# A change to a kernel

A Trainium2 kernel in Tile for eight cores. Each change is traced through the code before it is run; then its result is given, and at the end why.

## The inputs

From the reference program:

~~~python
D_MODEL = 1024
BATCH = 1
SEQ = 512
DEPTH = 2
N_MIXERS = 2
N_NSA_LAYERS = (DEPTH + 1) // 2
N_DIFF_LAYERS = DEPTH // 2
EPS = 1e-6
ROPE_THETA = 500000.0
ROT_FRACTION_DIV = 4
D_FF = 4 * D_MODEL
NEG_INF = -1e30
BIG = 1e9
NSA_HEAD_DIM = 64
NSA_HEADS = D_MODEL // NSA_HEAD_DIM
NSA_KV_GROUPS = 4
NSA_HPG = NSA_HEADS // NSA_KV_GROUPS
CMP_BLOCK = 32
CMP_STRIDE = 16
CMP_HIDDEN = 4 * NSA_HEAD_DIM
SLC_BLOCK = 64
SLC_TOPK = 16
WINDOW = 512
NSA_Q_BLOCK = 32
NSA_KV_WIDTH = NSA_KV_GROUPS * NSA_HEAD_DIM
NSA_IN_SPLITS = [NSA_HEADS * NSA_HEAD_DIM] + [NSA_KV_WIDTH] * 6 + [NSA_HEADS * 3]
NSA_IN_WIDTH = sum(NSA_IN_SPLITS)
DIFF_HEAD_DIM = 64
DIFF_HEADS = D_MODEL // (2 * DIFF_HEAD_DIM)
DIFF_IN_WIDTH = 3 * D_MODEL
ATTN_Q_BLOCK = 128
kernel_name = "hybrid_nsa_diffattn_sqrelu"
_drawn_inputs = setup_float32
def setup_float32(seed: int = 0) -> dict:
    key = jax.random.key(0)
    ks = list(jax.random.split(key, 24))
    nrm = lambda k, shape, s: jax.random.normal(k, shape, jnp.float32) * s
    LA, LB, hd = N_NSA_LAYERS, N_DIFF_LAYERS, NSA_HEAD_DIM
    return {
        "x": nrm(ks[0], (BATCH, SEQ, D_MODEL), 1.0),
        "attn_norm_g": 1.0 + nrm(ks[1], (DEPTH, D_MODEL), 0.02),
        "mlp_norm_g": 1.0 + nrm(ks[2], (DEPTH, D_MODEL), 0.02),
        "nsa_w_in": nrm(ks[3], (LA, D_MODEL, NSA_IN_WIDTH), D_MODEL ** -0.5),
        "nsa_ck_pos": nrm(ks[4], (LA, CMP_BLOCK, hd), 0.1),
        "nsa_ck_w1": nrm(ks[5], (LA, CMP_BLOCK * hd, CMP_HIDDEN), (CMP_BLOCK * hd) ** -0.5),
        "nsa_ck_w2": nrm(ks[6], (LA, CMP_HIDDEN, hd), CMP_HIDDEN ** -0.5),
        "nsa_cv_pos": nrm(ks[7], (LA, CMP_BLOCK, hd), 0.1),
        "nsa_cv_w1": nrm(ks[8], (LA, CMP_BLOCK * hd, CMP_HIDDEN), (CMP_BLOCK * hd) ** -0.5),
        "nsa_cv_w2": nrm(ks[9], (LA, CMP_HIDDEN, hd), CMP_HIDDEN ** -0.5),
        "nsa_w_out": nrm(ks[10], (LA, D_MODEL, D_MODEL), D_MODEL ** -0.5),
        "diff_w_in": nrm(ks[11], (LB, D_MODEL, DIFF_IN_WIDTH), D_MODEL ** -0.5),
        "diff_lq1": nrm(ks[12], (LB, DIFF_HEAD_DIM), 0.1),
        "diff_lk1": nrm(ks[13], (LB, DIFF_HEAD_DIM), 0.1),
        "diff_lq2": nrm(ks[14], (LB, DIFF_HEAD_DIM), 0.1),
        "diff_lk2": nrm(ks[15], (LB, DIFF_HEAD_DIM), 0.1),
        "diff_subln_g": 1.0 + nrm(ks[16], (LB, 2 * DIFF_HEAD_DIM), 0.02),
        "diff_w_out": nrm(ks[17], (LB, D_MODEL, D_MODEL), D_MODEL ** -0.5),
        "mlp_w_up": nrm(ks[18], (DEPTH, D_MODEL, D_FF), D_MODEL ** -0.5),
        "mlp_w_down": nrm(ks[19], (DEPTH, D_FF, D_MODEL), D_FF ** -0.5),
        "final_norm_g": 1.0 + nrm(ks[20], (D_MODEL,), 0.02),
    }
def setup_float32(seed=0):
    import zlib
    import numpy as np
    out = dict(_drawn_inputs(seed))
    spreads = {}
    factors = {'attn_norm_g': 4.751,
     'nsa_ck_pos': 8.0,
     'diff_lq1': 2.945,
     'diff_lq2': 200.0,
     'diff_lk2': 2.707,
     'diff_subln_g': 78.694,
     'final_norm_g': 25.757}
    for name, (base, spread) in spreads.items():
        noise = np.random.default_rng([zlib.crc32(name.encode()), seed]).standard_normal(out[name].shape)
        drawn = base * np.exp(spread * noise) if base else spread * noise
        out[name] = __import__('jax').numpy.asarray(drawn.astype(out[name].dtype))
    for name, factor in factors.items():
        out[name] = (out[name] * factor).astype(out[name].dtype)
    return out
def setup_inputs():
    return {k: jnp.asarray(v).astype(jnp.bfloat16) for k, v in setup_float32(0).items()}
~~~

## The kernel

This version passes the check below.

~~~python
import math
import numpy as np
import ml_dtypes
from concourse import mybir, bass
from concourse.kernels.custom_comms.mesh import tile_mesh_allgather_device, tile_mesh_alltoall_device
AF = mybir.ActivationFunctionType
ALU = mybir.AluOpType
AX = mybir.AxisListType
BF = mybir.dt.bfloat16
F32 = mybir.dt.float32
F16 = mybir.dt.float16
G8 = [list(range(8))]
EPS = 1e-6
P = 128
NCMP = 31
LINIT = 0.8 - 0.6 * math.exp(-0.3 * 1)
def input_shard_spec():
    ax = ("core_a", "core_b", "hbm")
    return {"mlp_w_up": (None, None, ax), "mlp_w_down": (None, ax, None)}
def _rope_np(pos):
    inv = 1.0 / (500000.0 ** (np.arange(0, 16, 2, dtype=np.float32) / 16))
    ang = pos.astype(np.float32)[:, None] * inv[None, :].astype(np.float32)
    return np.cos(ang).T, np.sin(ang).T
def _tables(pos):
    c, s = _rope_np(pos)
    n = len(pos)
    C = np.ones((128, n), np.float32)
    S = np.zeros((128, n), np.float32)
    for b in (0, 64):
        C[b:b + 8] = c
        C[b + 8:b + 16] = c
        S[b:b + 8] = s
        S[b + 8:b + 16] = s
    return C, S
def _consts():
    I = np.eye(128, dtype=np.float32)
    Rm = np.zeros((128, 128), np.float32)
    for b in (0, 64):
        for i in range(8):
            Rm[b + i + 8, b + i] = -1.0
            Rm[b + i, b + i + 8] = 1.0
    def dup(M, lo):
        o = np.zeros((128, 128), np.float32)
        blk = M[lo:lo + 64, lo:lo + 64]
        o[lo:lo + 64, 0:64] = blk
        o[lo:lo + 64, 64:128] = blk
        return o
    ones = np.ones((128, 128), np.float32)
    k = np.arange(128)
    maskq = np.where(k[None, :] > k[:, None], -1e30, 0.0)
    maskT = maskq.T.copy()
    t = np.arange(512)
    n = np.arange(NCMP)
    ok = (16 * n[None, :] + 31) <= t[:, None]
    cm = np.where(ok, 0.0, -1e29).astype(np.float32)
    cmq = np.zeros((128, 4, 32), np.float32)
    for q in range(4):
        cmq[:, q, :NCMP] = cm[q * 128:(q + 1) * 128]
    cmT = np.zeros((128, 512), np.float32)
    cmT[:NCMP] = np.where(ok, 0.0, -1e30).T
    cmT[64:64 + NCMP] = cmT[:NCMP]
    C, S = _tables(np.arange(512))
    Cc, Sc = _tables(np.arange(NCMP) * 16 + 31)
    pad = np.zeros((128, 1), np.float32)
    parts = [
        ("I", I), ("R", Rm), ("DIs", dup(I, 0)), ("DRs", dup(Rm, 0)), ("DIw", dup(I, 64)), ("DRw", dup(Rm, 64)),
        ("ones", ones), ("maskq", maskq), ("NI", -I), ("maskT", maskT),
        ("cmq", cmq.reshape(128, -1)), ("cmT", cmT), ("C", C), ("S", S),
        ("Cc", np.concatenate([Cc, pad], 1)), ("Sc", np.concatenate([Sc, pad], 1)),
    ]
    h16 = ("I", "R", "DIs", "DRs", "DIw", "DRw", "C", "S", "Cc", "Sc")
    d = dict(parts)
    b16 = ("I", "maskq", "maskT", "ones", "NI", "cmq", "cmT")
    return [[(k, d[k]) for k in h16], [(k, d[k]) for k in b16]]
def kernel(tc, ins, outs):
    nc = tc.nc
    out = outs[0]
    parts = _consts()
    tabs = []
    for ti, (pl, npd) in enumerate(zip(parts, (np.float16, ml_dtypes.bfloat16))):
        offs, o = {}, 0
        for nm, a in pl:
            offs[nm] = (o, a.shape[1])
            o += a.shape[1]
        tabs.append((offs, o, nc.inline_tensor(np.concatenate([a for _, a in pl], 1).astype(npd), name=f"ktab{ti}")))
    import contextlib
    es = contextlib.ExitStack()
    with es:
        cp = es.enter_context(tc.sbuf_pool(name="cp", bufs=1))
        wp = es.enter_context(tc.sbuf_pool(name="wp", bufs=1))
        ap = es.enter_context(tc.sbuf_pool(name="ap", bufs=1))
        tp = es.enter_context(tc.sbuf_pool(name="tp", bufs=2))
        ps = es.enter_context(tc.psum_pool(name="ps", bufs=1))
        def mm(shape, dt=F32):
            return ps.tile(shape, dt, name="mm", tag="mm", bufs=4)
        def sc():
            return ps.tile([P, 512], F32, name="sc", tag="sc", bufs=4)
        ET = mybir.EngineType
        es.enter_context(tc.manual_schedule(engines={ET.PE, ET.Activation, ET.DVE, ET.SP}))
        nc.scalar.preload_act_table_set("natural_log_exp_and_others")
        pid = nc.sync.partition_id()
        grp = nc.sync.snap(pid // 2)
        x = ins["x"]
        xo = cp.tile([64, 1024], BF, name="xo")
        nc.sync.dma_start(out=xo[:], in_=x[0].rearrange("(c t) f -> c t f", c=2)[:, bass.ds(pid * 32, 32), :])
        csts = [cp.tile([P, tabs[ti][1]], dt, name=f"cst{ti}") for ti, dt in ((0, F16), (1, BF))]
        gbc = wp.tile([64, 1024], BF, name="gbc")
        nc.scalar.dma_start(out=gbc[:], in_=ins["attn_norm_g"][0:1, :].to_broadcast([64, 1024]))
        csplit = 6 * 128
        nc.scalar.dma_start(out=csts[0][:, 0:csplit], in_=tabs[0][2][:, 0:csplit])
        def K(nm, ti=1):
            o, w = tabs[ti][0][nm]
            return csts[ti][:, o:o + w]
        def H(nm):
            return K(nm, 0)
        w_in = ins["nsa_w_in"][0].rearrange("(k p) c -> p k c", p=P)
        wq = wp.tile([P, 8, 128], BF, name="wq")
        wkv = wp.tile([P, 8, 3, 128], BF, name="wkv")
        wg = wp.tile([P, 8, 6], BF, name="wg")
        nc.sync.dma_start(out=wq[:], in_=w_in[:, :, bass.ds(pid * 128, 128)])
        place = [(0, 0), (0, 1), (1, 0), (2, 0), (1, 1), (2, 1)]
        def load_kv(i):
            s_, h_ = place[i]
            nc.sync.dma_start(out=wkv[:, :, s_, h_ * 64:(h_ + 1) * 64],
                              in_=w_in[:, :, bass.ds(grp * 64 + (1024 + 256 * i), 64)])
        load_kv(2)
        load_kv(4)
        nc.sync.dma_start(out=csts[0][:, csplit:], in_=tabs[0][2][:, csplit:])
        csplit1 = 5 * 128
        gb = cp.tile([P, 5, 8], F32, name="gb")
        gnat = cp.tile([5, 1024], BF, name="gnat")
        posn = cp.tile([32, 128], BF, name="posn")
        w1 = wp.tile([P, 32, 256], BF, name="w1", tag="w1")
        w2k = wp.tile([P, 2, 2, 64], BF, name="w2k")
        w2v = wp.tile([P, 2, 64], BF, name="w2v")
        def loads_b():
            load_kv(3)
            load_kv(5)
            load_kv(0)
            load_kv(1)
            nc.sync.dma_start(out=posn[:, 0:64], in_=ins["nsa_ck_pos"][0])
            nc.sync.dma_start(out=posn[:, 64:128], in_=ins["nsa_cv_pos"][0])
            nc.sync.dma_start(out=wg[:], in_=w_in[:, :, bass.ds(pid * 6 + 2560, 6)])
            nc.sync.dma_start(out=csts[1][:, 0:csplit1], in_=tabs[1][2][:, 0:csplit1])
            nc.sync.dma_start(out=w1[0:64], in_=ins["nsa_ck_w1"][0].rearrange("(j d) h -> d j h", d=64))
            nc.sync.dma_start(out=w1[64:128], in_=ins["nsa_cv_w1"][0].rearrange("(j d) h -> d j h", d=64))
            for dd in range(2):
                nc.sync.dma_start(out=w2k[:, :, dd, :], in_=ins["nsa_ck_w2"][0].rearrange("(a p) d -> p a d", p=P))
            nc.sync.dma_start(out=w2v[:], in_=ins["nsa_cv_w2"][0].rearrange("(a p) d -> p a d", p=P))
            nc.sync.dma_start(out=csts[1][:, csplit1:], in_=tabs[1][2][:, csplit1:])
            nc.sync.dma_start(out=gnat[0:2, :], in_=ins["attn_norm_g"][:, :])
            nc.sync.dma_start(out=gnat[2:4, :], in_=ins["mlp_norm_g"][:, :])
            nc.sync.dma_start(out=gnat[4:5, :], in_=ins["final_norm_g"][:].rearrange("(o f) -> o f", o=1))
        queued = []
        def bg_load(dst, src):
            i_ = nc.sync.dma_start(out=dst, in_=src)
            if len(queued) >= 2:
                tc.add_manual_dep(i_.ins, queued[-2].ins.name, mybir.DependencyInfo(mybir.DependencyClass.Sync, mybir.DependencyReason.SCHED_ONLY),
                                  reason="bounded outstanding loads")
            queued.append(i_)
        def bg_loads():
            for h in range(4):
                load_o(0, h)
            for h in range(2):
                load_up(0, h)
            for h in range(2):
                load_dn(0, h)
            for i in range(3):
                bg_load(wd[:, :, i, :], dw[:, :, bass.ds(pid * 128 + 1024 * i, 128)])
            for h in range(4):
                load_o(1, h)
            for h in range(2):
                load_up(1, h)
            for h in range(2):
                load_dn(1, h)
        def load_lam():
            for i, nm in enumerate(("diff_lq1", "diff_lk1", "diff_lq2", "diff_lk2")):
                nc.sync.dma_start(out=lv[:, i, :], in_=ins[nm][0:1, :].to_broadcast([P, 64]))
            nc.sync.dma_start(out=gsub[:], in_=ins["diff_subln_g"][0].rearrange("(p o) -> p o", o=1))
        def load_after(ap, src):
            nc.vector.tensor_copy(ap, src)
        wo, wup, wdn = [], [], []
        for l in range(2):
            wo.append(wp.tile([P, 8, 1024], BF, name=f"wo{l}", tag="w1" if l else "wo0"))
            wup.append(wp.tile([P, 8, 512], BF, name=f"wup{l}"))
            wdn.append(wp.tile([P, 4, 1024], BF, name=f"wdn{l}"))
        wd = wp.tile([P, 8, 3, 128], BF, name="wd")
        def load_o(l, h):
            src = ins["nsa_w_out" if l == 0 else "diff_w_out"][0].rearrange("(k p) c -> p k c", p=P)
            ks = slice(h * 2, h * 2 + 2)
            bg_load(wo[l][:, ks], src[:, ks])
        def load_up(l, h):
            ks = slice(h * 4, h * 4 + 4)
            bg_load(wup[l][:, ks], ins["mlp_w_up"][l].rearrange("(k p) c -> p k c", p=P)[:, ks])
        def load_dn(l, h):
            ks = slice(h * 2, h * 2 + 2)
            bg_load(wdn[l][:, ks], ins["mlp_w_down"][l].rearrange("(k p) c -> p k c", p=P)[:, ks])
        dw = ins["diff_w_in"][0].rearrange("(k p) c -> p k c", p=P)
        lv = cp.tile([P, 4, 64], BF, name="lv")
        gsub = cp.tile([P, 1], BF, name="gsub")
        I = K("I")
        I16 = H("I")
        ones = K("ones")
        NI = K("NI")
        cmq = K("cmq").rearrange("p (q n) -> p q n", q=4)
        zz = cp.tile([P, 512], BF, name="zz")
        nc.vector.memset(zz[:], 0.0)
        def warm(n):
            w_ = mm([P, 512])
            for i in range(n):
                nc.tensor.matmul(w_[:], zz[:, 0:128], zz[:], start=True, stop=True)
        epst = cp.tile([P, 1], F32, name="epst")
        nc.vector.memset(epst[:], EPS)
        qT = ap.tile([P, 512], F16, name="qT")
        ksT = ap.tile([P, 512], F16, name="ksT")
        kwT = ap.tile([P, 512], F16, name="kwT")
        kvp = [ap.tile([P, 32, 16], F16, name=f"kvp{i}") for i in range(2)]
        vsb = ap.tile([P, 4, 2, 65], F16, name="vsb")
        nc.gpsimd.memset(vsb[:], 1.0)
        esg = ap.tile([P, 4, 6], F32, name="esg")
        kcT = ap.tile([P, 32], F16, name="kcT")
        vcs = ap.tile([32, 65], F16, name="vcs")
        nc.gpsimd.memset(vcs[:], 1.0)
        qT1 = ap.tile([P, 512], F16, name="qT1")
        kT1 = ap.tile([P, 512], F16, name="kT1")
        v1 = ap.tile([P, 4, 129], F16, name="v1")
        nc.gpsimd.memset(v1[:], 1.0)
        posT = cp.tile([P, 32], BF, name="posT")
        def rstd_of(dst, ss, n, eps):
            l_ = tp.tile(list(dst.shape), F32, name="lnv")
            nc.scalar.activation(l_[:], ss, AF.Ln, bias=eps, scale=1.0 / n)
            nc.scalar.activation(dst, l_[:], AF.Exp, scale=-0.5)
        def a2a(c, src, dst):
            tile_mesh_alltoall_device(tc, dst, src, replica_groups=G8, stream=f"s{c}")
        def ag(c, src, dst):
            tile_mesh_allgather_device(tc, dst, src, "R p f -> S p R f", replica_groups=G8, stream=f"s{c}")
        ha0 = []
        def stage0():
            warm(16)
            ss = tp.tile([64, 1], F32, name="ss0", bufs=1)
            junk = tp.tile([64, 1024], BF, name="junk", bufs=1)
            nc.scalar.activation(junk[:], xo[:], AF.Square, accum_out=ss[:])
            r = tp.tile([64, 1], F32, name="r0", bufs=1)
            rstd_of(r[:], ss[:], 1024, epst[0:64])
            hn = tp.tile([64, 1024], F16, name="hn", bufs=1)
            nc.vector.scalar_tensor_tensor(hn[:], xo[:], r[:], gbc[:], ALU.mult, ALU.mult)
            pt = mm([P, 8, 64], F16)
            for ft in range(8):
                nc.tensor.transpose(pt[:, ft, :], hn[:, ft * 128:(ft + 1) * 128], I16[0:64, 0:64])
            warm(12)
            for c in range(2):
                hs = tp.tile([P, 8, 32], F16, name=f"hs{c}", bufs=1)
                eng = nc.vector.tensor_copy if c == 0 else nc.scalar.copy
                eng(hs[:], pt[:, :, c * 32:(c + 1) * 32])
                h_ = ap.tile([P, 8, 256], F16, name=f"hx{c}", tag=f"rx{c}", bufs=2)
                ag(c, hs[:].rearrange("p f t -> p (f t)"), h_[:])
                ha0.append(h_)
            h1 = hs[0:1].rearrange("p f t -> p (f t)")
            for dst, n in ((wkv[0:1, 0, 2, :], 128), (wkv[0:1, 0, 0, :], 128), (wg[0:1, 0, 0:1], 1), (posn[0:1, :], 128),
                           (csts[1][0:1, csplit1 - 1:csplit1 + 1], 2), (w2k[0:1, 0, :, 0], 2), (w2v[0:1, 0, 0:1], 1)):
                load_after(dst, h1[:, 0:n])
            load_after(w1[:, 0, 0:1], hs[:, 0, 0:1])
            load_after(gnat[:, 0:1], hs[0:5, 0, 0:1])
            loads_b()
            bg_loads()
            load_lam()
        def rope_ab(src, cs, n, Ct="C", St="S"):
            a = tp.tile([P, 256], F16, name="ra")
            b = tp.tile([P, 256], F16, name="rb")
            nc.vector.tensor_tensor(a[:, 0:n], src, H(Ct)[:, cs:cs + n], ALU.mult)
            nc.vector.tensor_tensor(b[:, 0:n], src, H(St)[:, cs:cs + n], ALU.mult)
            return a, b
        def rope_mm(dst, a, b, Im, Rm, n):
            nc.tensor.matmul(dst, Im, a[:, 0:n], start=True, stop=False)
            nc.tensor.matmul(dst, Rm, b[:, 0:n], start=False, stop=True)
        def proj(lhs, ha, m=P):
            hv = ha[:].rearrange("p r (f t) -> p r f t", t=32)
            p_ = mm([P, 256])
            for k in range(8):
                nc.tensor.matmul(p_[0:m], lhs(k), hv[:, :, k, :], start=(k == 0), stop=(k == 7))
            return p_
        def proj0(c, early=False):
            cs = c * 256
            ha = ha0[c]
            def kvc():
                cpj = proj(lambda k: wkv[:, k, 0, :], ha)
                if c == 0:
                    posx()
                for i in range(2):
                    nc.vector.tensor_tensor(kvp[i][:, c * 16:(c + 1) * 16, :], cpj[:].rearrange("p (n j) -> p n j", j=16),
                                            posT[:, i * 16:(i + 1) * 16].unsqueeze(1).to_broadcast([P, 16, 16]), ALU.add)
            if early:
                kvc()
                yield
            qp = proj(lambda k: wq[:, k, :], ha)
            qa, qb = rope_ab(qp[:], cs, 256)
            yield
            kp = proj(lambda k: wkv[:, k, 1, :], ha)
            ka, kb = rope_ab(kp[:], cs, 256)
            q2 = mm([P, 256])
            rope_mm(q2[:], qa, qb, I16, H("R"), 256)
            nc.scalar.copy(qT[:, cs:cs + 256], q2[:])
            yield
            vp = proj(lambda k: wkv[:, k, 2, :], ha)
            vt = tp.tile([P, 256], F16, name="vt")
            nc.scalar.copy(vt[:], vp[:])
            k2 = mm([P, 2, 256])
            rope_mm(k2[:, 0, :], ka, kb, H("DIs"), H("DRs"), 256)
            rope_mm(k2[:, 1, :], ka, kb, H("DIw"), H("DRw"), 256)
            nc.scalar.copy(ksT[:, cs:cs + 256], k2[:, 0, :])
            nc.vector.tensor_copy(kwT[:, cs:cs + 256], k2[:, 1, :])
            yield
            if not early:
                kvc()
            vq = mm([P, 2, 128], F16)
            for t in range(2):
                nc.tensor.transpose(vq[:, t, :], vt[:, t * 128:(t + 1) * 128], I16)
            nc.scalar.copy(vsb[:, 2 * c:2 * c + 2, :, 0:64], vq[:].rearrange("p t (b d) -> p t b d", b=2))
            yield
            gp = proj(lambda k: wg[:, k, :], ha, m=6)
            z = tp.tile([6, 256], F16, name="z")
            nc.vector.tensor_scalar(z[:], gp[0:6, :], -1.0, 80.0, ALU.mult, ALU.min)
            yield
            gt = mm([P, 2, 8], F16)
            for t in range(2):
                nc.tensor.transpose(gt[:, t, 0:6], z[:, t * 128:(t + 1) * 128], I16[0:6, 0:6])
            nc.scalar.activation(esg[:, 2 * c:2 * c + 2, :], gt[:, :, 0:6], AF.Exp)
            yield
        def consts():
            gps = mm([P, 8, 8], BF)
            for ft in range(8):
                nc.tensor.transpose(gps[:, ft, 0:5], gnat[0:5, ft * 128:(ft + 1) * 128], I[0:5, 0:5])
            nc.vector.tensor_copy(gb[:].rearrange("p g f -> p f g"), gps[:, :, 0:5])
        def posx():
            pps = mm([P, 32], BF)
            nc.tensor.transpose(pps[:], posn[:], I[0:32, 0:32])
            nc.vector.tensor_copy(posT[:], pps[:])
        lam = cp.tile([P, 4], F32, name="lam")
        ab = cp.tile([P, 2], F32, name="ab")
        epsc = cp.tile([P, 1], F32, name="epsc")
        gsc = cp.tile([P, 1], F32, name="gsc")
        def lamx():
            lsum = cp.tile([P, 2], F32, name="lsum")
            lj = cp.tile([P, 64], F32, name="lj")
            for i in range(2):
                nc.vector.tensor_tensor(lj[:], lv[:, 2 * i, :], lv[:, 2 * i + 1, :], ALU.mult)
                nc.vector.reduce_sum(lsum[:, i:i + 1], lj[:], axis=AX.X)
            lex = cp.tile([P, 2], F32, name="lex")
            nc.scalar.activation(lex[:], lsum[:], AF.Exp)
            nc.vector.tensor_tensor(lam[:, 0:1], lex[:, 0:1], lex[:, 1:2], ALU.subtract)
            nc.vector.tensor_scalar(lam[:, 0:1], lam[:, 0:1], LINIT, None, ALU.add)
            nc.vector.tensor_scalar(lam[:, 1:2], lam[:, 0:1], -1.0, None, ALU.mult)
            nc.vector.tensor_tensor(lam[:, 2:3], lam[:, 0:1], lam[:, 1:2], ALU.max)
            nc.vector.tensor_scalar(lam[:, 2:3], lam[:, 2:3], 1.0, None, ALU.max)
            nc.vector.reciprocal(ab[:, 0:1], lam[:, 2:3])
            nc.vector.tensor_tensor(ab[:, 1:2], lam[:, 1:2], ab[:, 0:1], ALU.mult)
            nc.vector.tensor_scalar(epsc[:], ab[:, 0:1], ab[:, 0:1], EPS, ALU.mult, ALU.mult)
            nc.vector.tensor_scalar(gsc[:], gsub[:], 1.0 - LINIT, None, ALU.mult)
        def compress():
            hk = mm([P, 2, 32])
            hv = mm([P, 2, 32])
            for hf in range(2):
                for j in range(32):
                    src = kvp[0][:, 0:31, j] if j < 16 else kvp[1][:, 1:32, j - 16]
                    for (lo, dst) in ((0, hk), (64, hv)):
                        nc.tensor.matmul(dst[:, hf, 0:31], w1[lo:lo + 64, j, hf * 128:(hf + 1) * 128],
                                         src[lo:lo + 64], start=(j == 0), stop=(j == 31))
            X = tp.tile([P, 2, 2, 31], F32, name="gx", bufs=1)
            Y = tp.tile([P, 2, 2, 31], F32, name="gy", bufs=1)
            g = tp.tile([P, 2, 2, 31], F16, name="gk", bufs=1)
            nc.scalar.activation(Y[:, 0], hk[:, :, 0:31], AF.Square)
            nc.scalar.activation(Y[:, 1], hv[:, :, 0:31], AF.Square)
            nc.vector.tensor_copy(X[:, 0], hk[:, :, 0:31])
            nc.vector.tensor_copy(X[:, 1], hv[:, :, 0:31])
            fl = lambda t: t[:].rearrange("p a b n -> p (a b n)")
            X_, Y_ = fl(X), fl(Y)
            nc.vector.tensor_scalar(Y_, Y_, 0.044715, 1.0, ALU.mult, ALU.add)
            nc.vector.tensor_tensor(Y_, Y_, X_, ALU.mult)
            nc.vector.tensor_scalar(Y_, Y_, -2.0 * math.sqrt(2.0 / math.pi), 40.0, ALU.mult, ALU.min)
            yield
            nc.scalar.activation(Y_, Y_, AF.Exp)
            nc.scalar.activation(Y_, Y_, AF.Ln, bias=1.0)
            nc.scalar.activation(Y_, Y_, AF.Exp, scale=-1.0)
            yield
            nc.vector.tensor_tensor(fl(g), X_, Y_, ALU.mult)
            yield
            kc = mm([P, 32])
            for hf in range(2):
                nc.tensor.matmul(kc[:, 0:31], w2k[:, hf, :, :].rearrange("p a d -> p (a d)"), g[:, 0, hf, :],
                                 start=(hf == 0), stop=(hf == 1))
            a, b = rope_ab(kc[:, 0:31], 0, 31, "Cc", "Sc")
            vc = mm([32, 64])
            for hf in range(2):
                nc.tensor.matmul(vc[0:31, :], g[:, 1, hf, :], w2v[:, hf, :], start=(hf == 0), stop=(hf == 1))
            nc.scalar.copy(vcs[0:31, 0:64], vc[0:31, :])
            yield
            kc2 = mm([P, 32])
            rope_mm(kc2[:, 0:31], a, b, I16, H("R"), 31)
            nc.vector.tensor_copy(kcT[:, 0:31], kc2[:, 0:31])
            yield
        def S1(q_, k_, qt):
            nk = qt + 1
            s = [sc(), sc()]
            qs = slice(qt * 128, (qt + 1) * 128)
            for h in range(2):
                lo = h * 64
                if nk > 1:
                    nc.tensor.matmul(s[h][:, 0:(nk - 1) * 128], q_[lo:lo + 64, qs], k_[lo:lo + 64, 0:(nk - 1) * 128], start=True, stop=True)
            for h in range(2):
                lo = h * 64
                nc.tensor.matmul(s[h][:, (nk - 1) * 128:nk * 128], q_[lo:lo + 64, qs], k_[lo:lo + 64, qs], start=True, stop=False)
            for h in range(2):
                nc.tensor.matmul(s[h][:, (nk - 1) * 128:nk * 128], I, K("maskq"), start=False, stop=True)
            mx = tp.tile([P, 2], F32, name="mx", bufs=3)
            dg = tp.tile([P, 2, 128], BF, name="dg", bufs=3)
            for h in range(2):
                nc.vector.reduce_max(mx[:, h:h + 1], s[h][:, 0:nk * 128], axis=AX.X)
                nc.vector.tensor_scalar(dg[:, h, :], NI, mx[:, h:h + 1], None, ALU.mult)
            return dg
        def S2(q_, k_, dg, qt):
            nk = qt + 1
            s = [sc(), sc()]
            qs = slice(qt * 128, (qt + 1) * 128)
            pT = tp.tile([P, 2, 512], F16, name="pT", bufs=3)
            for kt in range(nk):
                ks = slice(kt * 128, (kt + 1) * 128)
                for h in range(2):
                    lo = h * 64
                    nc.tensor.matmul(s[h][:, ks], k_[lo:lo + 64, ks], q_[lo:lo + 64, qs], start=(kt == 0), stop=False)
            ks = slice((nk - 1) * 128, nk * 128)
            for h in range(2):
                nc.tensor.matmul(s[h][:, ks], I, K("maskT"), start=False, stop=False)
            for h in range(2):
                nc.tensor.matmul(s[h][:, 0:nk * 128].rearrange("p (k q) -> p k q", q=128), ones,
                                 dg[:, h, :].unsqueeze(1).to_broadcast([P, nk, 128]), start=False, stop=True)
                nc.scalar.activation(pT[:, h, 0:nk * 128], s[h][:, 0:nk * 128], AF.Exp, scale=0.125)
            return pT
        oT = [ap.tile([P, 256], F16, name=f"oT{c}") for c in range(2)]
        osw = [ap.tile([P, 4, 64], F16, name=f"osw{q}") for q in range(4)]
        def scale_o(dst, o, nq, egs):
            den = tp.tile([P, 4], F32, name="den")
            nc.vector.tensor_scalar(den[:], o[:, :, 64], 1e-30, None, ALU.max)
            d2 = den[:].rearrange("p (a h) -> p a h", h=2)
            for a_, eg in enumerate(egs):
                nc.vector.scalar_tensor_tensor(d2[:, a_, :], eg, 1.0, d2[:, a_, :], ALU.add, ALU.mult)
            nc.vector.reciprocal(den[:], den[:])
            nc.vector.tensor_tensor(dst, o[:, :, 0:64], den[:].unsqueeze(2).to_broadcast([P, 4, 64]), ALU.mult)
        def gate(qt, i):
            return esg[:, qt, :].rearrange("p (h b) -> p b h", b=3)[:, i, :]
        def attn_sw(qts):
            us = [(qt, b) for qt in qts for b in range(2)]
            n = len(us)
            ngs, pts, os_ = {}, {}, {}
            kk = (ksT, kwT)
            for i in range(n + 2):
                if i < n:
                    qt, b = us[i]
                    ngs[i] = S1(qT, kk[b], qt)
                if 1 <= i <= n:
                    qt, b = us[i - 1]
                    pts[i - 1] = S2(qT, kk[b], ngs[i - 1], qt)
                if i >= 2:
                    qt, b = us[i - 2]
                    if b == 0:
                        os_[qt] = mm([P, 4, 65])
                    o = os_[qt]
                    for h in range(2):
                        for kt in range(qt + 1):
                            nc.tensor.matmul(o[:, b * 2 + h, :], pts[i - 2][:, h, kt * 128:(kt + 1) * 128], vsb[:, kt, b, :], start=(kt == 0), stop=(kt == qt))
                    if b == 1:
                        scale_o(osw[qt][:], o, 2, [gate(qt, 1), gate(qt, 2)])
                yield
        def attn_cmp(c):
            cs = slice(c * 256, (c + 1) * 256)
            s = [sc(), sc()]
            for q in range(2):
                qs = slice((2 * c + q) * 128, (2 * c + q + 1) * 128)
                for h in range(2):
                    lo = h * 64
                    nc.tensor.matmul(s[h][:, q * 32:q * 32 + 31], qT[lo:lo + 64, qs], kcT[lo:lo + 64, 0:31], start=True, stop=False)
                for h in range(2):
                    nc.tensor.matmul(s[h][:, q * 32:q * 32 + 31], I, cmq[:, 2 * c + q, 0:31], start=False, stop=True)
            mx = tp.tile([P, 2, 2], F32, name="mxc", bufs=1)
            dg = tp.tile([P, 2, 256], BF, name="dgc", bufs=1)
            for h in range(2):
                nc.vector.reduce_max(mx[:, h, :], s[h][:, 0:64].rearrange("p (q n) -> p q n", n=32)[:, :, 0:31], axis=AX.X)
                for q in range(2):
                    nc.vector.tensor_scalar(dg[:, h, q * 128:(q + 1) * 128], NI, mx[:, h, q:q + 1], None, ALU.mult)
            yield
            s = [sc(), sc()]
            for h in range(2):
                lo = h * 64
                nc.tensor.matmul(s[h][0:31, 0:256], kcT[lo:lo + 64, 0:31], qT[lo:lo + 64, cs], start=True, stop=False)
            for h in range(2):
                lo = h * 64
                nc.tensor.matmul(s[h][0:31, 0:256], I[lo:lo + 64, lo:lo + 31], K("cmT")[lo:lo + 64, cs], start=False, stop=False)
            for h in range(2):
                nc.tensor.matmul(s[h][0:31, 0:256], ones[:, 0:31], dg[:, h, :], start=False, stop=True)
            pc = tp.tile([32, 2, 256], F16, name="pc")
            for h in range(2):
                nc.scalar.activation(pc[0:31, h, :], s[h][0:31, 0:256], AF.Exp, scale=0.125)
            yield
            o = mm([P, 4, 65])
            for q in range(2):
                for h in range(2):
                    nc.tensor.matmul(o[:, q * 2 + h, :], pc[0:31, h, q * 128:(q + 1) * 128], vcs[0:31, :], start=True, stop=True)
            oc = tp.tile([P, 4, 64], F16, name="oc")
            scale_o(oc[:], o, 2, [gate(2 * c, 0), gate(2 * c + 1, 0)])
            yield
            op_ = mm([P, 256])
            for q in range(2):
                ow = osw[2 * c + q]
                for i, src in enumerate((ow[:, 0:2, :], ow[:, 2:4, :], oc[:, 2 * q:2 * q + 2, :])):
                    nc.tensor.matmul(op_[:, q * 128:(q + 1) * 128], src.rearrange("p h d -> p (h d)"), I16, start=(i == 0), stop=(i == 2))
            nc.scalar.copy(oT[c][:], op_[:])
            yield
        def a2a_o(l, c, src):
            r = ap.tile([P, 8, 32], F16, name=f"or{l}{c}")
            a2a(c, src[:].rearrange("p (s t) -> p s t", s=8), r[:])
            return r
        v8 = lambda t: t[:].rearrange("p (f t) -> p f t", t=32)
        def outproj(l, c, orr, xres, res):
            y = mm([P, 256])
            b = c * 32
            for ft in range(8):
                if ft == 4:
                    yield
                d = y[:, ft * 32:(ft + 1) * 32]
                fs = slice(ft * 128, (ft + 1) * 128)
                for k in range(8):
                    nc.tensor.matmul(d, wo[l][:, k, fs], orr[:, k, :], start=(k == 0), stop=(k == 7 and l == 1))
                if l == 0:
                    nc.tensor.matmul(d, xo[b:b + 32, fs], I[b:b + 32, b:b + 32], start=False, stop=True)
            xr = ap.tile([P, 256], F32, name=f"xr{l}{c}")
            if l == 0:
                nc.vector.tensor_copy(xr[:], y[:])
            else:
                nc.vector.tensor_tensor(xr[:], y[:], xres[:], ALU.add)
            xg = gmul(xr, 2 + l, BF, "xg")
            xa = ap.tile([P, 8, 256], BF, name=f"xa{l}{c}", tag=f"rx{c}", bufs=2)
            ag(c, xg[:], xa[:])
            sq = square(xr)
            res += [xr, xa]
            yield
            p_ = sumsq(sq)
            r2 = ap.tile([P, 32], F32, name=f"r2{l}{c}")
            nc.vector.tensor_scalar(r2[:], p_[:], 1.0 / 1024, EPS, ALU.mult, ALU.add)
            nc.vector.reciprocal(r2[:], r2[:])
            res.append(r2)
            yield
        def square(xr):
            sq = tp.tile([P, 256], BF, name="sq", bufs=3)
            nc.scalar.activation(sq[:], xr[:], AF.Square)
            return sq
        def sumsq(sq):
            p_ = mm([P, 32])
            for ft in range(8):
                nc.tensor.matmul(p_[:], ones, sq[:, ft * 32:(ft + 1) * 32], start=(ft == 0), stop=(ft == 7))
            return p_
        def gmul(xr, gi, dt, name):
            xg = tp.tile([P, 256], dt, name=name)
            nc.vector.tensor_tensor(v8(xg), v8(xr), gb[:, gi, :].unsqueeze(2).to_broadcast([P, 8, 32]), ALU.mult)
            return xg
        def up(l, c, xa, res):
            xv = xa[:].rearrange("p r (f t) -> p r f t", t=32)
            uT = ap.tile([P, 4, 256], BF, name=f"uT{l}{c}", tag=f"uT{c}")
            res.append(uT)
            for f2 in range(2):
                up_ = mm([P, 2, 256])
                for fi in range(2):
                    if fi:
                        yield
                    ff = f2 * 2 + fi
                    for k in range(8):
                        nc.tensor.matmul(up_[:, fi, :], wup[l][:, k, ff * 128:(ff + 1) * 128], xv[:, :, k, :], start=(k == 0), stop=(k == 7))
                u = tp.tile([P, 512], F32, name="u", bufs=1)
                uf = up_[:].rearrange("p a b -> p (a b)")
                nc.scalar.activation(u[:], uf, AF.Relu)
                nc.vector.tensor_tensor(uT[:, 2 * f2:2 * f2 + 2, :].rearrange("p a b -> p (a b)"), u[:], uf, ALU.mult)
                yield
        def down(l, c, uT, res):
            ys = ap.tile([P, 8, 8, 32], BF, name=f"ys{l}{c}", tag=f"ys{c}")
            for f2 in range(4):
                yp = mm([P, 2, 256])
                for fi in range(2):
                    ft = f2 * 2 + fi
                    for k in range(4):
                        nc.tensor.matmul(yp[:, fi, :], wdn[l][:, k, ft * 128:(ft + 1) * 128], uT[:, k, :], start=(k == 0), stop=(k == 3))
                dst = ys[:, :, 2 * f2:2 * f2 + 2, :].rearrange("p s f t -> p f s t")
                src = yp[:].rearrange("p f (s t) -> p f s t", t=32)
                nc.scalar.copy(dst[:, 0], src[:, 0])
                nc.vector.tensor_copy(dst[:, 1], src[:, 1])
                yield
            yr = ap.tile([P, 8, 256], BF, name=f"yr{l}{c}", tag=f"yr{c}")
            a2a(c, ys[:].rearrange("p s f t -> p s (f t)"), yr[:])
            res.append(yr)
        def mlp_sum(l, c, yr, r2, xr):
            sp = mm([P, 256])
            for r in range(8):
                nc.tensor.matmul(sp[:], I, yr[:, r, :], start=(r == 0), stop=(r == 7))
            t = tp.tile([P, 256], F32, name="yt")
            nc.vector.tensor_tensor(v8(t), sp[:].rearrange("p (f t) -> p f t", t=32), r2[:].unsqueeze(1).to_broadcast([P, 8, 32]), ALU.mult)
            x2 = ap.tile([P, 256], F32, name=f"x2{l}{c}")
            nc.vector.tensor_tensor(x2[:], t[:], xr[:], ALU.add)
            return x2
        def normed(xr, gi, name, dt, out, perm=False):
            sq = square(xr)
            xg = gmul(xr, gi, F32, "xgf")
            yield
            p_ = sumsq(sq)
            r = tp.tile([P, 32], F32, name="rn")
            rstd_of(r[:], p_[:], 1024, epst[:])
            h = tp.tile([P, 256], dt, name=name)
            if perm:
                hv_ = h[:].rearrange("p (i f t) -> p f i t", i=2, t=32)
                xv_ = xg[:].rearrange("p (f i t) -> p f i t", i=2, t=32)
                for i in range(2):
                    nc.vector.tensor_tensor(hv_[:, :, i], xv_[:, :, i], r[:].unsqueeze(1).to_broadcast([P, 4, 32]), ALU.mult)
            else:
                nc.vector.tensor_tensor(v8(h), v8(xg), r[:].unsqueeze(1).to_broadcast([P, 8, 32]), ALU.mult)
            out.append(h)
        def h1x(c, x2, res):
            o = []
            yield from normed(x2, 1, "h1", F16, o)
            ha = ap.tile([P, 8, 256], F16, name=f"ha{c}", tag=f"rx{c}", bufs=2)
            ag(c, o[0][:], ha[:])
            res.append(ha)
            yield
        def proj1(c, ha):
            cs = c * 256
            ab_ = []
            for i in range(2):
                qp = proj(lambda k: wd[:, k, i, :], ha)
                ab_.append(rope_ab(qp[:], cs, 256))
                yield
            vp = proj(lambda k: wd[:, k, 2, :], ha)
            vt = tp.tile([P, 256], F16, name="vt")
            nc.scalar.copy(vt[:], vp[:])
            for i, dst in ((0, qT1), (1, kT1)):
                q2 = mm([P, 256])
                rope_mm(q2[:], *ab_[i], I16, H("R"), 256)
                (nc.scalar.copy if i == 0 else nc.vector.tensor_copy)(dst[:, cs:cs + 256], q2[:])
            yield
            vq = mm([P, 2, 128], F16)
            for t in range(2):
                nc.tensor.transpose(vq[:, t, :], vt[:, t * 128:(t + 1) * 128], I16)
            nc.vector.tensor_copy(v1[:, 2 * c:2 * c + 2, 0:128], vq[:])
            yield
        oT1 = [ap.tile([P, 256], F16, name=f"oT1{c}") for c in range(2)]
        def attn1(c):
            us = [2 * c, 2 * c + 1]
            n = 2
            ngs, pts, on_ = {}, {}, {}
            for i in range(n + 3):
                if i < n:
                    ngs[i] = S1(qT1, kT1, us[i])
                if 1 <= i <= n:
                    pts[i - 1] = S2(qT1, kT1, ngs[i - 1], us[i - 1])
                if 2 <= i < n + 2:
                    qt = us[i - 2]
                    pT = pts[i - 2]
                    o = mm([P, 2, 129])
                    for h in range(2):
                        for kt in range(qt + 1):
                            nc.tensor.matmul(o[:, h, :], pT[:, h, kt * 128:(kt + 1) * 128], v1[:, kt, :], start=(kt == 0), stop=(kt == qt))
                    rd = tp.tile([P, 2], F32, name="rd")
                    nc.vector.reciprocal(rd[:], o[:, :, 128])
                    nc.vector.tensor_tensor(rd[:], rd[:], ab[:], ALU.mult)
                    t1 = tp.tile([P, 128], F32, name="t1")
                    nc.vector.tensor_scalar(t1[:], o[:, 1, 0:128], rd[:, 1:2], None, ALU.mult)
                    od = tp.tile([P, 128], F32, name="od")
                    nc.vector.scalar_tensor_tensor(od[:], o[:, 0, 0:128], rd[:, 0:1], t1[:], ALU.mult, ALU.add)
                    junk = tp.tile([P, 128], F32, name="junk2")
                    ss = tp.tile([P, 1], F32, name="ss2")
                    nc.scalar.activation(junk[:], od[:], AF.Square, accum_out=ss[:])
                    r = tp.tile([P, 1], F32, name="r2d")
                    rstd_of(r[:], ss[:], 128, epsc[:])
                    on = tp.tile([P, 128], F16, name="on")
                    nc.vector.tensor_scalar(on[:], od[:], r[:], None, ALU.mult)
                    on_[qt] = on
                if i >= 3:
                    qt = us[i - 3]
                    op_ = mm([P, 128], F16)
                    nc.tensor.transpose(op_[:], on_[qt][:], I16)
                    nc.vector.tensor_scalar(oT1[c][:, (qt % 2) * 128:(qt % 2 + 1) * 128], op_[:], gsc[:], None, ALU.mult)
                yield
        def final(c, x4):
            o = []
            yield from normed(x4, 4, "hf", BF, o, perm=True)
            h = o[0]
            yield
            p_ = mm([P, 2, 128], BF)
            for i in range(2):
                nc.tensor.transpose(p_[:, i, :], h[:, i * 128:(i + 1) * 128], I)
            fo = tp.tile([P, 256], BF, name="fo")
            nc.vector.tensor_copy(fo[:], p_[:].rearrange("p a b -> p (a b)"))
            oa = ap.tile([P, 8, 256], BF, name=f"oa{c}", tag=f"rx{c}", bufs=2)
            ag(c, fo[:], oa[:])
            for fl in range(4):
                src = oa[fl * 32:(fl + 1) * 32]
                dst = out[0, c * 256:(c + 1) * 256, fl * 256:(fl + 1) * 256].rearrange("(r t) d -> t r d", t=32)
                eng = nc.sync if fl % 2 == 0 else nc.scalar
                eng.dma_start(out=dst, in_=src)
            yield
        def drain(g):
            for _ in g:
                pass
        def weave(*gs):
            gs = list(gs)
            while gs:
                for g in list(gs):
                    try:
                        next(g)
                    except StopIteration:
                        gs.remove(g)
        A, B = 0, 1
        def seq(*items):
            for it in items:
                g, n = it if isinstance(it, tuple) else (it, 1)
                if callable(g):
                    g()
                    continue
                for _ in range(n):
                    next(g, None)
        ors = {}
        def send_o(l, c, src):
            ors[l, c] = a2a_o(l, c, src)
        def finish(g, fn=None):
            drain(g)
            if fn:
                fn()
        W = lambda n: (lambda: warm(n))
        rA, rB, uA, uB, yA, yB = [], [], [], [], [], []
        hA, hB = [], []
        stage0()
        pA, pB, swA, swB, cA, cB = proj0(A), proj0(B, True), attn_sw([0, 1]), attn_sw([2, 3]), attn_cmp(A), attn_cmp(B)
        cp_ = compress()
        seq((pA, 5), swA, pA, pB, swA, pB, swA, pB, W(2), cp_, swA, pB, cp_, swA, cp_, pB, cp_, swA, cp_, pB,
            cA, swB, W(1), cA, W(2), cA, swB, W(1), cA, W(2), cA, W(1), cA)
        drain(swA)
        drain(pB)
        drain(cA)
        send_o(0, A, oT[A])
        consts()
        oA = outproj(0, A, ors[0, A], None, rA)
        seq(swB, W(2), cB, swB, (oA, 2), swB, W(2), cB, oA, swB, W(2), cB)
        drain(swB)
        gA = up(0, A, rA[1], uA)
        seq(gA, cB, W(1), cB, gA, cB, gA, cB)
        drain(cB)
        send_o(0, B, oT[B])
        drain(gA)
        lamx()
        dA = down(0, A, uA[0], yA)
        oB = outproj(0, B, ors[0, B], None, rB)
        seq((oB, 2), dA, oB, (dA, 4))
        gB = up(0, B, rB[1], uB)
        seq((gB, 3))
        x2A = mlp_sum(0, A, yA[0], rA[2], rA[0])
        nA = h1x(A, x2A, hA)
        seq(nA, gB, nA)
        drain(gB)
        dB = down(0, B, uB[0], yB)
        seq((dB, 3))
        pA = proj1(A, hA[0])
        seq((pA, 2), (dB, 2), (pA, 1))
        a1A, a1B = attn1(A), attn1(B)
        seq(pA, a1A, W(2), a1A, W(1))
        x2B = mlp_sum(0, B, yB[0], rB[2], rB[0])
        nB = h1x(B, x2B, hB)
        seq(nB, W(4), nB, a1A, W(4), a1A, W(4), a1A)
        drain(a1A)
        send_o(1, A, oT1[A])
        seq(W(4))
        pB = proj1(B, hB[0])
        seq(pB, pB)
        for t in (rA, rB, uA, uB, yA, yB):
            t.clear()
        oA = outproj(1, A, ors[1, A], x2A, rA)
        seq(pB, (oA, 2), pB)
        drain(pB)
        seq(a1B, oA, W(2), a1B, W(2))
        drain(oA)
        gA = up(1, A, rA[1], uA)
        seq(gA, a1B, gA, a1B, gA, a1B)
        drain(a1B)
        send_o(1, B, oT1[B])
        drain(gA)
        dA = down(1, A, uA[0], yA)
        oB = outproj(1, B, ors[1, B], x2B, rB)
        seq((oB, 2), dA, oB, (dA, 4))
        gB = up(1, B, rB[1], uB)
        seq((gB, 3))
        x4A = mlp_sum(1, A, yA[0], rA[2], rA[0])
        fA = final(A, x4A)
        seq(fA, gB, fA)
        drain(gB)
        dB = down(1, B, uB[0], yB)
        seq(dB, fA)
        drain(fA)
        drain(dB)
        seq(W(22))
        x4B = mlp_sum(1, B, yB[0], rB[2], rB[0])
        fB = final(B, x4B)
        drain(fB)
~~~

## The check

Each version is built for the chip and then run in the instruction-level simulator with its race detector on. The run must end, and the outputs must be finite and agree with the reference within bounds. A version can fail by a data race, a semaphore race, a deadlock, NaN or inf, wrong values, a read of memory that it has not written, or a refusal by the build. The simulator fills memory that was never written with NaN and refuses most reads of bytes that still belong to an earlier tile. Tile gives a tile its slot at its first write; tiles of one tag take their slots in the order in which the code first writes them, while other ready work may be reordered; a deadlock over slots is found when the kernel is built.

## Change 1, to the kernel above

~~~diff
--- before.py
+++ after.py
@@ -46,6 +46,7 @@
         o[lo:lo + 64, 64:128] = blk
         return o
     ones = np.ones((128, 128), np.float32)
+    NI2 = -np.concatenate([np.eye(64), np.eye(64)], 0).astype(np.float32)
     k = np.arange(128)
     maskq = np.where(k[None, :] > k[:, None], -1e30, 0.0)
     maskT = maskq.T.copy()
@@ -64,7 +65,7 @@
     pad = np.zeros((128, 1), np.float32)
     parts = [
         ("I", I), ("R", Rm), ("DIs", dup(I, 0)), ("DRs", dup(Rm, 0)), ("DIw", dup(I, 64)), ("DRw", dup(Rm, 64)),
-        ("ones", ones), ("maskq", maskq), ("NI", -I), ("maskT", maskT),
+        ("ones", ones), ("maskq", maskq), ("NI", NI2), ("maskT", maskT),
         ("cmq", cmq.reshape(128, -1)), ("cmT", cmT), ("C", C), ("S", S),
         ("Cc", np.concatenate([Cc, pad], 1)), ("Sc", np.concatenate([Sc, pad], 1)),
     ]
@@ -126,7 +127,7 @@
         load_kv(2)
         load_kv(4)
         nc.sync.dma_start(out=csts[0][:, csplit:], in_=tabs[0][2][:, csplit:])
-        csplit1 = 5 * 128
+        csplit1 = 4 * 128 + 64
         gb = cp.tile([P, 5, 8], F32, name="gb")
         gnat = cp.tile([5, 1024], BF, name="gnat")
         posn = cp.tile([32, 128], BF, name="posn")
@@ -412,7 +413,7 @@
             for h in range(2):
                 nc.tensor.matmul(s[h][:, (nk - 1) * 128:nk * 128], I, K("maskq"), start=False, stop=True)
             mx = tp.tile([P, 2], F32, name="mx", bufs=3)
-            dg = tp.tile([P, 2, 128], BF, name="dg", bufs=3)
+            dg = tp.tile([P, 2, 64], BF, name="dg", bufs=3)
             for h in range(2):
                 nc.vector.reduce_max(mx[:, h:h + 1], s[h][:, 0:nk * 128], axis=AX.X)
                 nc.vector.tensor_scalar(dg[:, h, :], NI, mx[:, h:h + 1], None, ALU.mult)
@@ -428,11 +429,15 @@
                     lo = h * 64
                     nc.tensor.matmul(s[h][:, ks], k_[lo:lo + 64, ks], q_[lo:lo + 64, qs], start=(kt == 0), stop=False)
             ks = slice((nk - 1) * 128, nk * 128)
-            for h in range(2):
-                nc.tensor.matmul(s[h][:, ks], I, K("maskT"), start=False, stop=False)
-            for h in range(2):
-                nc.tensor.matmul(s[h][:, 0:nk * 128].rearrange("p (k q) -> p k q", q=128), ones,
-                                 dg[:, h, :].unsqueeze(1).to_broadcast([P, nk, 128]), start=False, stop=True)
+            for half in range(2):
+                for h in range(2):
+                    lo = 64 * (h ^ half)
+                    nc.tensor.matmul(s[h][:, 0:nk * 128].rearrange("p (k q) -> p k q", q=128)[:, :, lo:lo + 64], ones[lo:lo + 64, :],
+                                     dg[lo:lo + 64, h, :].unsqueeze(1).to_broadcast([64, nk, 64]), start=False, stop=(half == 1))
+                if half == 0:
+                    for h in range(2):
+                        nc.tensor.matmul(s[h][:, ks], I, K("maskT"), start=False, stop=False)
+            for h in range(2):
                 nc.scalar.activation(pT[:, h, 0:nk * 128], s[h][:, 0:nk * 128], AF.Exp, scale=0.125)
             return pT
         oT = [ap.tile([P, 256], F16, name=f"oT{c}") for c in range(2)]
@@ -481,21 +486,24 @@
                 for h in range(2):
                     nc.tensor.matmul(s[h][:, q * 32:q * 32 + 31], I, cmq[:, 2 * c + q, 0:31], start=False, stop=True)
             mx = tp.tile([P, 2, 2], F32, name="mxc", bufs=1)
-            dg = tp.tile([P, 2, 256], BF, name="dgc", bufs=1)
+            dg = tp.tile([P, 2, 2, 64], BF, name="dgc", bufs=1)
             for h in range(2):
                 nc.vector.reduce_max(mx[:, h, :], s[h][:, 0:64].rearrange("p (q n) -> p q n", n=32)[:, :, 0:31], axis=AX.X)
                 for q in range(2):
-                    nc.vector.tensor_scalar(dg[:, h, q * 128:(q + 1) * 128], NI, mx[:, h, q:q + 1], None, ALU.mult)
+                    nc.vector.tensor_scalar(dg[:, h, q, :], NI, mx[:, h, q:q + 1], None, ALU.mult)
             yield
             s = [sc(), sc()]
             for h in range(2):
                 lo = h * 64
                 nc.tensor.matmul(s[h][0:31, 0:256], kcT[lo:lo + 64, 0:31], qT[lo:lo + 64, cs], start=True, stop=False)
-            for h in range(2):
-                lo = h * 64
-                nc.tensor.matmul(s[h][0:31, 0:256], I[lo:lo + 64, lo:lo + 31], K("cmT")[lo:lo + 64, cs], start=False, stop=False)
-            for h in range(2):
-                nc.tensor.matmul(s[h][0:31, 0:256], ones[:, 0:31], dg[:, h, :], start=False, stop=True)
+            for half in range(2):
+                for h in range(2):
+                    lo = 64 * (h ^ half)
+                    nc.tensor.matmul(s[h][0:31, 0:256].rearrange("p (k q) -> p k q", q=128)[:, :, lo:lo + 64], ones[lo:lo + 64, 0:31],
+                                     dg[lo:lo + 64, h, :, :], start=False, stop=(half == 1))
+                if half == 0:
+                    for h in range(2):
+                        nc.tensor.matmul(s[h][0:31, 0:256], I[:, 0:31], K("cmT")[:, cs], start=False, stop=False)
             pc = tp.tile([32, 2, 256], F16, name="pc")
             for h in range(2):
                 nc.scalar.activation(pc[0:31, h, :], s[h][0:31, 0:256], AF.Exp, scale=0.125)
~~~

### Trace

1. The diff in order.
 - `_consts`: new `NI2`, two stacked 64x64 negated identities, shape [128, 64].
 - `parts`: the name "NI" now holds `NI2`, so table 1 loses 64 columns.
 - `csplit1`: 640 becomes 576; it splits the two loads of `csts[1]`.
 - `S1`: tag `dg` becomes [P, 2, 64].
 - `S2`: one K=128 matmul per head becomes two K=64 matmuls over 64-column halves, with the `maskT` matmuls between the halves (banks of tag `sc`).
 - `attn_cmp`: `dgc` becomes [P, 2, 2, 64]; the same halving, with the `cmT` matmul widened to K=128.

2. Table layout. `b16 = ("I", "maskq", "maskT", "ones", "NI", "cmq", "cmT")` gives starts 0, 128, 256, 384, 512, 576, 704 and an end at 1216. Offsets come from `a.shape[1]`, so `K("NI")` is columns 512:576 and `K("cmq")` is 576:704. Does the split still fall between NI and cmq? 4*128+64 = 576, so the first load carries I, maskq, maskT, ones and NI, and the second carries cmq and cmT. The touch `csts[1][0:1, csplit1 - 1:csplit1 + 1]` writes columns 575 and 576, one in each load, so both loads still follow it. All 1216 columns are loaded, into a tile sized from `tabs[ti][1]`.

3. Contents of the diagonal. `nc.vector.tensor_scalar(dg[:, h, :], NI, mx[:, h:h + 1], None, ALU.mult)` has output [128, 64] and input [128, 64], both bf16 in SBUF, with a per-partition fp32 scalar. dg[k, h, j] is -mx[k] where k mod 64 = j, else zero. Every element is written. `mx` is finite: S1 always includes the unmasked diagonal key, and the compressed mask is -1e29, which bf16 holds in range. Off-diagonal products are therefore zeros, not NaN.

4. S2 arithmetic, h=0, qt=0 (nk=1). Half 0 has lo=0: `ones[0:64, :]` against dg[0:64, 0, :] puts -mx[j] in column j for j in 0..63, on all 128 output partitions. Half 1 has lo=64: contraction rows 64..127 put -mx[64+j] in column 64+j. For h=1, lo is 64 and then 0, so both ranges are also covered once. At qt=3 (nk=4), the output view [128, 4, 64] has block step 128, and the moving operand `to_broadcast([64, nk, 64])` repeats dg four times, 256 columns. Every key block gets the same maxima, those of the one query block. At qt=1 the free shapes are [2, 64] on both sides.

5. Do the accumulate bits make the strided writes add rather than overwrite? The score loop has `start=(kt == 0)`: kt=0 clears the bank and sets columns 0..127, and kt=1..3 find clear bits, overwrite and set 128..511. By the time half 0 is issued, all nk*128 columns are set, and every later matmul has `start=False`. The Trainium skill's page on PSUM says such a matmul adds where the bit is set. It adds.

6. Is the stop flag lost somewhere? For h=0, columns 0..63 of each block last get a matmul with `stop=False`; the stop falls on columns 64..127. The same PSUM page says last_mm behaves as 0x0 with no observable effect. The Exp read needs every writer finished, and Tile tracks the accesses to `s[h]`. No printed line requires a stop per column; this leaves a small uncertainty.

7. Row tiles. K=64 operands at partitions 0 and 64 occupy different row tiles, and the PSUM page warns that two row tiles must not write one bank at once, and the Tile page that queue order is not enough across row tiles. Issue order for the last trip:
 - scores: h0 rows 0-63 to bank s0; h1 rows 64-127 to bank s1;
 - half 0: h0 rows 0-63 to s0; h1 rows 64-127 to s1;
 - `maskT`: K=128 to s0, then K=128 to s1;
 - half 1: h0 rows 64-127 to s0; h1 rows 0-63 to s1.
 Can half 0 of h0 overlap half 1 of h0 in s0? Between them stand two matmuls that use all four row groups, including the rows of both. The full-array matmul cannot stream beside either half, and the TensorE page says matmuls start and complete in program order. Adjacent K=64 instructions on different rows always target different banks: `s[h]` gives h0 to s0 and h1 to s1. After half 1, the next matmuls into those slots wait for the Exp read to release them. No two row tiles share a bank in flight.

8. Mask order. The half 0 columns now get -mx before -1e30, the half 1 columns after it. A masked entry ends near -1e30 either way and its exp is zero; for an allowed entry the mask adds zero, so s - mx survives. The values agree with the old order.

9. `attn_cmp`. `dg[:, h, q, :]` is written for q=0,1 and h=0,1, filling all 256 columns. Half 0, h=0: `ones[0:64, 0:31]` against dg[0:64, 0, :, :], [64, 2, 64], into s0[0:31] viewed as [31, 2, 64]. Column q*128+lo+j gets -mx[lo+j, q]. Right, for both heads. The first matmul covers columns 0:256 with `start=True`, so all bits are set. The bank and row order repeats that of step 7, since the `cmT` matmul is now K=128.

10. Does K=128 on `cmT` add the mask twice? `cmT[64:64 + NCMP]` duplicates it, but `I[:, 0:31]` has ones only at rows 0..30 and zeros in rows 64..127. Those rows give 0 * -1e30, a finite zero. Each output row n gets cmT[n] once. For t below 31, mx is about -1e29, so dg adds about 1e29 against -1e30: the sum is near -9e29 and exp gives 0; `scale_o` clamps the denominator at 1e-30 as before.

11. Legality. `ones` and dg slices start at the same partition, 0 or 64, both bf16; output starts at partition 0; 256 fp32 columns at most, inside one bank. SBUF use shrinks. Slots of `dg` and `dgc` have the same write and read sequence, with two reads more per head that the release of the tile covers.

12. The riskiest new access is the pair of row-tile writes into one `sc` bank, closed by the K=128 mask matmuls issued under `if half == 0`. The diagonal algebra, the table split and the mask duplication all close. What remains is the stop flag of step 6. The forecast is a pass.

Verdict before the run: it passes the check (chance of passing: 85 in 100).

### Result

The version failed with a data race.

~~~text
concourse.bass_interp.WorkerRaceCondition: Worker process crashed during simulation: 1 (exit code 1), 2 (exit code 1), 3 (exit code 1), 4 (exit code 1), 5 (exit code 1), 6 (exit code 1), 8 (exit code 1)
Worker 1 raised bass_rust.PsumBankConflict: PSUM bank conflict (core 0): PE WRITE(sc_409) and the earlier PE WRITE(sc_409) both use PSUM bank 4, partitions 0-31, and nothing orders them: the earlier instruction is PE instruction #212 and engine PE is only synchronized with PE instructions through #178. PSUM collision: two Tensor Engine matmuls from different row tiles (stationary operands at SBUF partitions 0 and 64, tiling mode 64x128) write the same PSUM bank quadrant (partitions 0-127 and 0-127) without ordering. The PE array runs different row tiles of one tiling mode concurrently; on trn2 [cut]
Prior Instruction I-414 :  PE Matmult out=[dt.float32@sc_409_set:[[512, 128], [1, 64]]] in=[dt.bfloat16@dg_377_set:[[128, 64], [1, 64]], dt.bfloat16@cst1_117_set+384:[[1216, 64], [1, 128]]] start_tensor_calc=False stop_tensor_calc=False tile_size=(64, 128) tile_position=(0, 0) ldweights=False  layer=timed_kernel
Current Instruction I-418 :  PE Matmult out=[dt.float32@sc_409_set+64:[[512, 128], [1, 64]]] in=[dt.bfloat16@dg_377_set+8192:[[128, 64], [1, 64]], dt.bfloat16@cst1_117_set+78208:[[1216, 64], [1, 128]]] start_tensor_calc=False stop_tensor_calc=True tile_size=(64, 128) tile_position=(64, 0) ldweights=False  update:S[PE_88]+=7 layer=timed_kernel
Prior Instruction Traceback:
File "kernel.py", line 746, in kernel
seq((pA, 5), swA, pA, pB, swA, pB, swA, pB, W(2), cp_, swA, pB, cp_, swA, cp_, pB, cp_, swA, cp_, pB,
File "kernel.py", line 732, in seq
next(g, None)
File "kernel.py", line 466, in attn_sw
pts[i - 1] = S2(qT, kk[b], ngs[i - 1], qt)
~~~

## Trying a fix

The message, cut after "on trn2", names two writes of head 0 in `S2` to `sc_409`, bank 4. I-414 contracts rows 0-63 into columns 0-63; I-418 starts `dg` at 8192 = 64*128 and the ones at 78208 = 64*1216 + 384, so it contracts rows 64-127 into columns 64-127. The earlier one is PE #212, and PE is synchronized only through #178. Step 7 relied on the K=128 mask matmul between them, but that is queue order, not a wait. The fault is `lo = 64 * (h ^ half)` used as a K=64 row range in half 1, in `attn_cmp` too. Each bank must keep one 64-row tile. Half 0 already uses its scores' rows; half 1 can contract all 128 rows against ones zeroed outside its half, keeping the narrow diagonals.

~~~diff
--- before.py
+++ after.py
@@ -207,4 +207,8 @@
         zz = cp.tile([P, 512], BF, name="zz")
         nc.vector.memset(zz[:], 0.0)
+        oh = cp.tile([P, 2, 128], BF, name="oh")
+        nc.vector.memset(oh[:], 0.0)
+        nc.vector.memset(oh[0:64, 0, :], 1.0)
+        nc.vector.memset(oh[64:128, 1, :], 1.0)
         def warm(n):
             w_ = mm([P, 512])
@@ -433,6 +437,7 @@
                 for h in range(2):
                     lo = 64 * (h ^ half)
-                    nc.tensor.matmul(s[h][:, 0:nk * 128].rearrange("p (k q) -> p k q", q=128)[:, :, lo:lo + 64], ones[lo:lo + 64, :],
-                                     dg[lo:lo + 64, h, :].unsqueeze(1).to_broadcast([64, nk, 64]), start=False, stop=(half == 1))
+                    rows, kr = (slice(lo, lo + 64), 64) if half == 0 else (slice(0, P), P)
+                    nc.tensor.matmul(s[h][:, 0:nk * 128].rearrange("p (k q) -> p k q", q=128)[:, :, lo:lo + 64], oh[rows, h ^ half, :],
+                                     dg[rows, h, :].unsqueeze(1).to_broadcast([kr, nk, 64]), start=False, stop=(half == 1))
                 if half == 0:
                     for h in range(2):
@@ -500,6 +505,7 @@
                 for h in range(2):
                     lo = 64 * (h ^ half)
-                    nc.tensor.matmul(s[h][0:31, 0:256].rearrange("p (k q) -> p k q", q=128)[:, :, lo:lo + 64], ones[lo:lo + 64, 0:31],
-                                     dg[lo:lo + 64, h, :, :], start=False, stop=(half == 1))
+                    rows = slice(lo, lo + 64) if half == 0 else slice(0, P)
+                    nc.tensor.matmul(s[h][0:31, 0:256].rearrange("p (k q) -> p k q", q=128)[:, :, lo:lo + 64], oh[rows, h ^ half, 0:31],
+                                     dg[rows, h, :, :], start=False, stop=(half == 1))
                 if half == 0:
                     for h in range(2):
~~~

Every K=64 write to a bank now uses the rows of that head's scores; the rest are K=128, a mix the passing kernel already had. The zeroed ones multiply finite diagonals, so the other half adds zero. `oh` takes 512 bytes per partition, while `dg` and `dgc` had each given up 768. What remains is a read of columns whose last matmul had `stop=False`, which the race may have hidden; the written-bits should not depend on it. Chance of passing: 86 in 100.

The patched version passed the check.

The run confirms the rule in simulation: each `sc` tile is now written from one 64-row half, apart from the K=128 matmuls, and the columns ending on `stop=False` were read without a fault. It was not run on a chip, and the `attn_cmp` hunk was not tested alone. It cures the fault, keeps the 64-column diagonals and gives up K=64 in half 1. The forecast's "each given up 768" is false for `dgc`: 1024 - 512 = 512 bytes. "must keep one" is too strong: a real wait between the writes would do.

## Why change 1 failed

The Trainium skill's PSUM page gives the rule: different row tiles may not write one bank at once, and software must order them. Before the change, the diagonal matmul was K=128 and each head's K=64 matmuls stayed on that head's own row half.

For a chip, the skill's measured collision is for two row tiles of one tiling mode. Whether a full-array matmul between them separates them in time is not settled; not run.

The trace in hindsight. Step 7 went wrong. It found the exact pair and quoted the rule that queue order does not prevent the collision, then closed it with "The full-array matmul cannot stream beside either half, and the TensorE page says matmuls start and complete in program order." The first half was assumed. The second half is program order, while the row-tile warning asks software to synchronize the two writes. The printed code shows no wait between the halves: they and the mask matmuls are all PE instructions, which Tile leaves in queue order.

Step 12 repeated the error by naming the `if half == 0` matmuls as the closing line, and step 9 carried it to `attn_cmp`. The stop flag of step 6 did no harm: the patched version still ends half of each bank's columns on `stop=False` and passed. Step 11 miscounts without consequence: each head's part of `dg` is read by two matmuls where one read it before, which is one read more per head, not two. Steps 2 to 4 recount correctly: 576, 1216, and both column halves covered once per head.

To carry over. When matmuls from different row tiles of one tiling mode, here K=64 halves at partitions 0 and 64, write one PSUM bank on the same partitions, look for a real synchronization between them; a full-array matmul issued between them does not count as one for the detector.
